# A change to a kernel

A Trainium2 kernel in raw Bass. Each change is traced through the code before it is run; then its result is given, and at the end why.

## The inputs

From the reference program:

~~~python
D_MODEL = 1024
BATCH = 1
SEQ = 2048
DEPTH = 1
CHUNK = 64
CONV_CH = 512
CONV_HEADS = 8
CONV_WIDTH = 31
SSM_CH = 512
SSM_GROUP_CH = 16
SSM_GROUPS = SSM_CH // SSM_GROUP_CH
SSM_STATE = 64
D_MIX = CONV_CH + SSM_CH
D_IN = 2 * CONV_CH + SSM_CH
N_EXPERTS = 64
TOP_K = 8
N_ROUTE_GROUPS = 8
TOPK_ROUTE_GROUPS = 4
D_EXPERT = 256
ROUTED_SCALE = 2.5
MOE_BLOCK = 128
NORM_EPS = 1e-6
kernel_name = 'hymba_conformer_s5_moe_block'
_drawn_inputs = setup_inputs
def setup_inputs(seed: int = 0) -> dict:
    key = jax.random.key(seed)
    ks = iter(jax.random.split(key, 40))
    f32 = jnp.float32
    def nrm(shape, scale):
        return jax.random.normal(next(ks), shape, f32) * scale
    def gain(shape):
        return 1.0 + nrm(shape, 0.05)
    L = DEPTH
    G, P, H = SSM_GROUPS, SSM_STATE, SSM_GROUP_CH
    inp = {}
    inp['x'] = nrm((BATCH, SEQ, D_MODEL), 1.0)
    inp['c'] = nrm((BATCH, D_MODEL), 1.0)
    inp['w_ada'] = nrm((L, D_MODEL, 6 * D_MODEL), D_MODEL ** -0.5)
    inp['b_ada'] = nrm((L, 6 * D_MODEL), 0.02)
    inp['g_pre_mix'] = gain((L, D_MODEL))
    inp['g_post_mix'] = gain((L, D_MODEL))
    inp['w_in'] = nrm((L, D_MODEL, D_IN), D_MODEL ** -0.5)
    inp['conv_w'] = nrm((L, CONV_WIDTH, 1, CONV_CH), CONV_WIDTH ** -0.5)
    inp['conv_b'] = nrm((L, CONV_CH), 0.02)
    inp['conv_ln_g'] = gain((L, CONV_CH))
    inp['conv_ln_b'] = nrm((L, CONV_CH), 0.02)
    inp['ssm_a_re'] = -0.5 + nrm((L, G, P), 0.01)
    inp['ssm_a_im'] = jnp.broadcast_to(jnp.pi * jnp.arange(P, dtype=f32), (L, G, P)) + nrm((L, G, P), 0.01)
    inp['ssm_log_dt'] = jax.random.uniform(next(ks), (L, G), f32, minval=math.log(0.001), maxval=math.log(0.1))
    inp['ssm_b_re'] = nrm((L, G, P, H), (2 * H) ** -0.5)
    inp['ssm_b_im'] = nrm((L, G, P, H), (2 * H) ** -0.5)
    inp['ssm_c_re'] = nrm((L, G, H, P), (2 * P) ** -0.5)
    inp['ssm_c_im'] = nrm((L, G, H, P), (2 * P) ** -0.5)
    inp['ssm_d'] = nrm((L, SSM_CH), 1.0)
    inp['ssm_w_glu'] = nrm((L, SSM_CH, SSM_CH), SSM_CH ** -0.5)
    inp['ssm_b_glu'] = nrm((L, SSM_CH), 0.02)
    inp['g_out_conv'] = gain((L, CONV_CH))
    inp['g_out_ssm'] = gain((L, SSM_CH))
    inp['w_out'] = nrm((L, D_MIX, D_MODEL), D_MIX ** -0.5)
    inp['g_pre_ffn'] = gain((L, D_MODEL))
    inp['g_post_ffn'] = gain((L, D_MODEL))
    inp['w_router'] = nrm((L, D_MODEL, N_EXPERTS), D_MODEL ** -0.5)
    inp['b_router'] = nrm((L, N_EXPERTS), 0.01)
    inp['we_gate'] = nrm((L, N_EXPERTS, D_MODEL, D_EXPERT), D_MODEL ** -0.5)
    inp['we_up'] = nrm((L, N_EXPERTS, D_MODEL, D_EXPERT), D_MODEL ** -0.5)
    inp['we_down'] = nrm((L, N_EXPERTS, D_EXPERT, D_MODEL), D_EXPERT ** -0.5)
    inp['ws_gate'] = nrm((L, D_MODEL, D_EXPERT), D_MODEL ** -0.5)
    inp['ws_up'] = nrm((L, D_MODEL, D_EXPERT), D_MODEL ** -0.5)
    inp['ws_down'] = nrm((L, D_EXPERT, D_MODEL), D_EXPERT ** -0.5)
    return inp
def setup_inputs(seed=0):
    import zlib
    import numpy as np
    out = dict(_drawn_inputs(seed))
    spreads = {}
    factors = {'ssm_a_re': 5.791, 'ssm_b_glu': 2.85}
    for name, (base, spread) in spreads.items():
        noise = np.random.default_rng([zlib.crc32(name.encode()), seed]).standard_normal(out[name].shape)
        drawn = base * np.exp(spread * noise) if base else spread * noise
        out[name] = __import__('jax').numpy.asarray(drawn.astype(out[name].dtype))
    for name, factor in factors.items():
        out[name] = (out[name] * factor).astype(out[name].dtype)
    return out
~~~

## The kernel

This version passes the check below. Parts that the changes do not touch are left out, as marked.

~~~python
from contextlib import ExitStack
import numpy as np
import concourse.bass as bass
from concourse import mybir
ALU = mybir.AluOpType
ACT = mybir.ActivationFunctionType
AX = mybir.AxisListType
F32 = mybir.dt.float32
F32R = mybir.dt.float32r
BF16 = mybir.dt.bfloat16
I32 = mybir.dt.int32
U32 = mybir.dt.uint32
P = 128
T, D = 2048, 1024
KD = D // P
NH = 2
HT = T // NH
TPH = HT // P
NT = T // P
# ... lines 20 to 25 left out
G, HG, S = 32, 16, 64
NPR = G // 2
E, TOPK, NG, TOPG = 64, 8, 8, 4
DE = 256
FE = DE // P
BLK = 128
NB = (T * TOPK + E * (BLK - 1)) // BLK + 1
NB += NB % 2
NROW = NB + 2
NCOL = NB + 4
EPS = 1e-6
AREA = 50104
# ... lines 38 to 43 stand in the diff
        self.eng, self.sem, self.n = eng, sem, 0
    def add(self, ins):
        ins.then_inc(self.sem, 1)
# ... lines 47 to 50 left out
    def do(self, *instructions):
        for ins in instructions:
            self.add(ins)
        self.sync()
def numbered(keys):
    return {k: n for n, k in enumerate(keys)}
def build(nc, A, out):
    ctx = ExitStack()
    with ctx:
        def sb(name, shape, dt=F32):
            return ctx.enter_context(nc.sbuf_tensor(name, shape, dt))
        def sem(name):
            return ctx.enter_context(nc.semaphore(name))
        def dram(name, shape, dt=F32):
            return nc.dram_tensor(name, shape, dt).ap()
        mod_d = dram("mod_d", [6, D])
# ... lines 67 to 69 left out
        x1_d = dram("x1_d", [T, D])
        h2_d = dram("h2_d", [T + BLK, D])
        acc_d = dram("acc_d", [T + BLK, D])
        rows_d = dram("rows_d", [P * NCOL, 2])
        be_d = dram("be_d", [3 * P], I32)
        with nc.sbuf_tensor("arena", [P, AREA], F32) as arena:
            pass
        with ExitStack() as low:
            raw = low.enter_context(nc.sbuf_tensor("raw", [P, 2 * WSLOT], F32))
            whi = low.enter_context(nc.sbuf_tensor("whi", [P, 2 * WSLOT], F32R))
            wlo = low.enter_context(nc.sbuf_tensor("wlo", [P, 2 * WSLOT], F32R))
            with nc.sbuf_tensor("ws_raw", [P, WC], F32) as ws_raw:
                pass
            xhi, xlo = (low.enter_context(nc.sbuf_tensor(n, [P, D], F32R)) for n in ("xhi", "xlo"))
# ... lines 84 to 86 left out
        def cut(n):
# ... lines 88 to 90 left out
            return arena[:, a:a + n]
        big0 = cut(8192)
        us = cut(4096)
        ut = cut(4096)
# ... lines 95 to 104 left out
        UT = ut.rearrange("p (g c) -> p g c", g=G)
        GA = ut.rearrange("p (q i c) -> p q i c", q=CT, i=CH)
# ... lines 107 to 117 left out
        xb = xbr.rearrange("p (s n) -> p s n", s=3)
# ... lines 119 to 135 left out
        st = sb("st", [P, 64])
# ... lines 137 to 139 left out
        seg = bo
        segb = [ytok, ly]
        psm = ctx.enter_context(nc.psum_tensor("psm", [P, 8, 512], F32))
# ... lines 143 to 148 stand in the diff
        s_ada_in0 = sem("ada_in0")
        s_ada_in1 = sem("ada_in1")
        s_small_in = sem("small_in")
# ... lines 152 to 194 left out
        s_h2_ready = sem("h2_ready")
        s_h2_out0 = sem("h2_out0")
        s_h2_out1 = sem("h2_out1")
        s_ws_lo = sem("ws_lo")
        s_xg_in0 = sem("xg_in0")
        s_xg_in1 = sem("xg_in1")
        s_y_act = sem("y_act")
# ... lines 202 to 217 stand in the diff
        s_const_ok = sem("const_ok")
        s_nat_ready = sem("nat_ready")
        s_csig_ok = sem("csig_ok")
# ... lines 221 to 263 left out
        s_whi_ready = sem("whi_ready")
        s_rows_back = sem("rows_back")
        s_fs_ready = sem("fs_ready")
        s_dve_step = sem("dve_step")
        s_v_ready = sem("v_ready")
        s_bn_ready = sem("bn_ready")
        s_row_ready = sem("row_ready")
        s_ro_ready = sem("ro_ready")
# ... lines 272 to 285 stand in the diff
        s_ya_out = sem("ya_out")
        tpk = []
        mmk = []
# ... lines 289 to 333 left out
        wada = [us.rearrange("p (k n) -> p k n", k=KD), ut.rearrange("p (k n) -> p k n", k=KD)]
# ... lines 335 to 339 left out
        first = [(nar[:, 0:S], A["ssm_a_re"][0]), (nar[:, S:P], A["ssm_a_re"][0]),
                 (nai[:, 0:S], A["ssm_a_im"][0]), (nai[:, S:P], A["ssm_a_im"][0]),
                 (ndt[:, 0:1], A["ssm_log_dt"][0].unsqueeze(1)),
# ... lines 343 to 359 left out
        V, SC, TE, PO, SY = nc.vector, nc.scalar, nc.tensor, nc.gpsimd, nc.sync
# ... lines 361 to 364 left out
        ob = ut[:, 0:1024]
        h2b = ut[:, 1024:3072].rearrange("p (s n) -> p s n", s=2)
        junk = ut[:, 3072:4096]
# ... lines 368 to 370 left out
        def cut2(size, shape=None, dt=F32, base=tabs, **kw):
            a = cur[0]
            cur[0] += size
            r = base[:, a:a + size]
            if dt is not F32:
                r = r.bitcast(dt)
            return r.rearrange(shape, **kw) if shape else r
        wr = cut2(512, "p (k e) -> p k e", k=KD)
        scores, biased, bm, rep, pen, rbias = (cut2(64) for _ in range(6))
        v8 = cut2(64, "p (g m) -> p g m", g=NG)
        cmpa, cmpb = (cut2(64, "p (g m) -> p g m", g=NG) for _ in range(2))
        gs, rank, gm, gp, t8 = (cut2(8) for _ in range(5))
        gsum = cut2(8)
        selbf = cut2(512, "p (i e) -> p i e", dt=BF16, i=NT)
        selcum = cut2(544, "p (i e) -> p i e", dt=BF16, i=NT + 1)
        selall = cut2(1024, "p (i e) -> p i e", i=NT)
        gwall = cut2(1024, "p (i e) -> p i e", i=NT)
# ... lines 388 to 400 stand in the diff
        cur[0] = 2816
        W = work
        rinit = cut2(2 * NCOL, "p (b w) -> p b w", base=W, w=2)
        tabl = cut2(2 * NCOL, "p (b w) -> p b w", base=W, w=2)
        pint = cut2(64, dt=I32, base=W)
        bep = cut2(3, base=W)
        bei = cut2(3, dt=I32, base=W)
        bidx = cut2(2, base=W)
        mint = cut2(1, dt=I32, base=W)
        idxg = [cut2(1, dt=U32, base=W) for _ in range(2)]
        nbi = cut2(1, dt=I32, base=W)
        nbm = cut2(1, dt=I32, base=W)
        idxs = cut2(1, dt=U32, base=W)
        assert cur[0] <= 3904, cur[0]
        bof = bo.rearrange("p a n -> p (a n)")
        berow = bof[0:1, 0:3 * P].bitcast(I32)
# ... lines 417 to 419 left out
        n_split, n_come, n_base = (ly[0:1, NROW + n * E:NROW + (n + 1) * E].bitcast(I32) for n in range(3))
        ordi, splits = (ytok[0:1, n * NROW:(n + 1) * NROW].bitcast(I32) for n in range(2))
        xg = [xbr[:, 0:1024], xbr[:, 1024:2048]]
        XH, XL = (a[:, :].rearrange("p (k t) -> p k t", k=KD) for a in (xhi, xlo))
        HH, HL = (a[:, :].rearrange("p (f t) -> p f t", f=FE) for a in (hhi, hlo))
# ... lines 425 to 430 stand in the diff
            if h == 1:
                sgk += [("ln", 0, i) for i in range(TPH)]
# ... lines 433 to 438 left out
        def _(sp):
            for dst, src in first:
                SY.dma_start(dst, src, allow_slow_non_contiguous=True).then_inc(s_par_in, 16)
            for n in range(12):
# ... lines 443 to 447 left out
                if n == 1:
                    for dst, src in small:
                        SY.dma_start(dst, src, allow_slow_non_contiguous=True).then_inc(s_small_in, 16)
                if n >= 1:
                    sp.wait_ge(s_seg_ok, n)
                    SY.dma_start(modf[(n - 1) * 512:n * 512].unsqueeze(0), seg[0:1, (n - 1) % 2, :]).then_inc([s_mod_out0, s_mod_out1][(n - 1) % 2], 16)
            sp.wait_ge(s_seg_ok, 12)
            SY.dma_start(modf[11 * 512:12 * 512].unsqueeze(0), seg[0:1, 1, :]).then_inc(s_mod_out1, 16)
# ... lines 456 to 467 left out
            SY.dma_start(xb[:, 2, :], A["g_pre_mix"][0].partition_broadcast(P)).then_inc(s_rows_in, 16)
            xin = [s_x_in0, s_x_in1, s_x_in2]
            def load_x(n):
# ... lines 471 to 475 left out
                SY.dma_start(xb[:, n % 3, :], x_t[n]).then_inc(xin[n % 3], 16)
# ... lines 477 to 545 left out
            def load_w(base, gate, up, down, number, split=None):
# ... lines 547 to 559 left out
                SY.dma_start(raw[:, bass.ds(base + WG, FE * D)].rearrange("p (k f) -> p k f", k=FE),
                             down.rearrange("(k p) f -> p k f", p=P)).then_inc(s_wdown_in, 16)
            def load_expert(n, number):
                e = sp.value_load(berow[0:1, bass.ds(n + 2 * P, 1)], min_val=0, max_val=E - 1)
                base, split = (n & 1) * WSLOT, None
                if not isinstance(n, int):
                    split, number, base = (sp.value_load(a[:, bass.ds(n, 1)], min_val=m, max_val=t)
                                           for a, m, t in ((n_split, 1, E), (n_come, 16, 16 * E), (n_base, 0, WSLOT)))
                load_w(base, A["we_gate"][0, bass.ds(e, 1)].rearrange("a k f -> (a k) f"),
                       A["we_up"][0, bass.ds(e, 1)].rearrange("a k f -> (a k) f"),
                       A["we_down"][0, bass.ds(e, 1)].rearrange("a k f -> (a k) f"), number, split)
# ... lines 571 to 574 left out
            SY.dma_start(gu[:, :, 0, :], A["ws_gate"][0, 0:D // 2].rearrange("(k p) f -> p k f", p=P)).then_inc(s_ws_in, 16)
            SY.dma_start(gu[:, :, 1, :], A["ws_up"][0, 0:D // 2].rearrange("(k p) f -> p k f", p=P)).then_inc(s_ws_in, 16)
            for w in range(2):
                sp.wait_ge([s_bo_out0, s_bo_out1][w], 16 * (len(bok) // 2))
            def load_tile(i):
# ... lines 580 to 586 left out
                SY.dma_start(xb[:, i % 2, :], x_t[i]).then_inc([s_xs_in0, s_xs_in1][i % 2], 16)
            sp.wait_ge(s_zero_ok, 1)
            SY.dma_start(h2_d[T:T + BLK, :], xb[:, 2, :]).then_inc(s_h2z_out, 16)
            SY.dma_start(acc_d[T:T + BLK, :], xb[:, 2, :]).then_inc(s_h2z_out, 16)
            load_tile(0)
            load_tile(1)
            for i in range(NT):
                sp.wait_ge(s_x1_ready, i + 1)
                SY.dma_start(x1_d[i * P:(i + 1) * P, :], xb[:, i % 2, :]).then_inc([s_x1_out0, s_x1_out1][i % 2], 16)
                sp.wait_ge(s_h2_ready, i + 1)
# ... lines 597 to 599 left out
                if i == 5:
                    sp.wait_ge(s_ws_lo, 1)
                    SY.dma_start(gu[:, :, 0, :], A["ws_gate"][0, D // 2:D].rearrange("(k p) f -> p k f", p=P)).then_inc(s_ws_in, 16)
                    SY.dma_start(gu[:, :, 1, :], A["ws_up"][0, D // 2:D].rearrange("(k p) f -> p k f", p=P)).then_inc(s_ws_in, 16)
# ... lines 604 to 610 left out
            def load_rows(b, w):
                SY.dma_start(xg[w], h2_d[bass.ds(b * BLK, BLK), :]).then_inc([s_xg_in0, s_xg_in1][w], 16)
            def store_y(b, w):
                sp.wait_ge(s_y_act, b + 1)
                SY.dma_start(acc_d[bass.ds(b * BLK, BLK), :], yb[w]).then_inc([s_y_out0, s_y_out1][w], 16)
            def step_rows(b, w):
                sp.wait_ge(s_xt_full, b + 2)
                load_rows(b + 3, 1 - w)
# ... lines 619 to 624 stand in the diff
            load_rows(3, 1)
            step_rows(1, 1)
            with sp.Fori(2, 6, 2) as b:
                step_rows(b, 0)
                step_rows(b + 1, 1)
            sp.wait_ge(s_be_back, 16)
# ... lines 631 to 638 left out
            for i in range(12, 15):
                SY.dma_start(xps[i], x1_d[i * P:(i + 1) * P, :]).then_inc(s_xp_in, 16)
            nexp = sp.value_load(mint[0:1, 0:1], min_val=TOPK, max_val=E)
            with sp.Fori(2, nexp) as n:
                load_expert(n, 0)
            nexp = sp.value_load(mint[0:1, 0:1], min_val=TOPK, max_val=E)
            for i in range(12):
                if i == 0:
                    sp.wait_ge(s_wlo_ready, nexp)
                    sp.wait_ge(s_wlow_ready, nexp)
# ... lines 649 to 668 stand in the diff
                if n >= banks:
                    pe.wait_ge(free, n - banks + 1)
                return ring[n % banks]
# ... lines 672 to 715 left out
            def to_hT(h):
                for i in range(TPH):
                    n = h * TPH + i
                    pe.wait_ge(s_xn_ready, n + 1)
                    for c in range(2):
                        b = take_tp(("hT", h, i, c))
                        for k in range(4):
                            m = TE.transpose(b[:, k * P:(k + 1) * P], xb[:, n % 3, (4 * c + k) * P:(4 * c + k + 1) * P], ident[:, :])
# ... lines 724 to 828 left out
            def turn_h2(i):
                pe.wait_ge(s_h2_ready, i + 1)
# ... lines 831 to 877 left out
            TE.matmul(psm[:, 1, DE:DE + E], oneb[:, :], selcum[:, NT, :], start=True, stop=True).then_inc(s_pos_full, 1)
# ... lines 879 to 952 left out
        def _(act):
            ch = Chain(act, s_act_step)
            act.wait_ge(s_par_in, 16 * NFIRST)
            SC.activation(csig[:, :], ccol[:, :], ACT.Sigmoid).then_inc(s_csig_ok, 1)
            ch.do(SC.activation(ndt[:, 1:2], ndt[:, 0:1], ACT.Exp))
            SC.mul(ndt[:, 2:3], ndt[:, 1:2], 8.0).then_inc(s_dt_ready, 1)
# ... lines 959 to 967 left out
            SC.copy(nden, nar).then_inc(s_nat_trig, 1)
            xin = [s_x_in0, s_x_in1, s_x_in2]
            def to_hT(h):
                def square(n):
# ... lines 972 to 976 left out
                    SC.activation(work[:, 2048:3072], xb[:, n % 3, :], ACT.Square, accum_out=st[:, n:n + 1]).then_inc(s_sq_ready, 1)
                def evac(i):
                    for c in range(2):
                        n = TPN["hT", h, i, c]
                        act.wait_ge(s_tp_full, n + 1)
                        SC.copy(hT[:, 4 * c:4 * c + 4, i * P:(i + 1) * P], tp[n % 2].rearrange("p (k t) -> p k t", k=4)).then_inc(s_tp_free, 1)
# ... lines 983 to 985 left out
                for i in range(TPH):
# ... lines 987 to 990 left out
                    SC.activation(xb[:, n % 3, :], xb[:, n % 3, :], ACT.Copy, scale=st[:, 32 + n:33 + n]).then_inc(s_xr_ready, 1)
# ... lines 992 to 994 left out
            def z_ssm(h):
                for j in range(CH):
                    n = MMN["zs", h, j]
                    act.wait_ge(s_mm_full, n + 1)
                    SC.copy(U[:, :, j, :], mm[n % 2].rearrange("p (g h) -> p g h", g=G)).then_inc(s_mm_free, 1)
            def u_transposed(h):
                for n in range(8):
                    k = TPN["UT", h, n]
                    act.wait_ge(s_tp_full, k + 1)
                    SC.copy(ut[:, n * 512:(n + 1) * 512], tp[k % 2]).then_inc(s_tp_free, 1)
            def z_conv(h):
                for q in range(CT):
                    for b in range(2):
# ... lines 1008 to 1013 left out
                        SC.copy(v[:, q, PAD + b * 512:PAD + (b + 1) * 512], mm[n % 2]).then_inc(s_mm_free, 1)
# ... lines 1015 to 1018 left out
                        SC.activation(sg[k % 2], mm[(n + 1) % 2], ACT.Sigmoid).then_inc(s_mm_free, 1)
            def outputs(h):
                for n in range(8):
# ... lines 1022 to 1024 left out
                    SC.activation(o, mm[k % 2].rearrange("p (g i h) -> p g i h", g=4, i=CH), ACT.Gelu_apprx_tanh).then_inc(s_mm_free, 1)
            def g_transposed(h):
                for q in range(CT):
                    for c in range(2):
# ... lines 1029 to 1031 left out
                        SC.copy(o, tp[n % 2].rearrange("p (i c) -> p i c", i=4)).then_inc(s_tp_free, 1)
            def glu(h):
                for b in range(2):
                    for q in range(CT):
# ... lines 1036 to 1039 left out
                        SC.activation(sg[k % 2], mm[n % 2], ACT.Sigmoid, bias=col[:, 3, q:q + 1]).then_inc(s_mm_free, 1)
            def norm_turns(h):
                for i in range(TPH + 1):
                    if i < TPH:
# ... lines 1044 to 1047 left out
                        SC.copy(ytok[:, :], tp[n % 2]).then_inc(s_tp_free, 1)
                    if i >= 1:
# ... lines 1050 to 1058 left out
                        SC.activation(sg[k % 2], ly[:, :], ACT.Sigmoid).then_inc(s_ly_full, 1)
# ... lines 1060 to 1070 left out
            def square_mix(i):
# ... lines 1072 to 1074 left out
                SC.activation(us[:, 2048:3072], us[:, (i % 2) * 1024:(i % 2 + 1) * 1024], ACT.Square).then_inc(s_sqm_ready, 1)
            square_mix(0)
            for i in range(NT + 2):
                c0 = 16 * (i % 2)
                if i < NT:
# ... lines 1080 to 1083 left out
                    SC.activation(ob, psm[:, 0:2, :].rearrange("p a n -> p (a n)"), ACT.Copy, scale=st[:, c0 + 2:c0 + 3]).then_inc(s_oa_ready, 1)
                if i + 1 < NT:
                    square_mix(i + 1)
                if i >= 2:
# ... lines 1088 to 1090 left out
                    SC.copy(us[:, 3072:4096], psm[:, 2:4, :].rearrange("p a n -> p (a n)")).then_inc(s_h2t_free, 1)
                if i < NT:
# ... lines 1093 to 1095 left out
                    SC.activation(junk, ob, ACT.Square, accum_out=st[:, c0 + 4:c0 + 5]).then_inc(s_so_ready, 1)
                if i >= 2:
# ... lines 1098 to 1100 left out
                    SC.activation(scores, psm[:, 7, 0:E], ACT.Sigmoid).then_inc(s_sc_ready, 1)
                if i in (5, 10, 15):
                    n = i // 5 - 1
                    act.wait_ge(s_ws_in, (32, 64, 80)[n])
                    SC.copy(whi[:, WSLOT + n * WC:WSLOT + (n + 1) * WC], wsr).then_inc(s_ws_hi, 1)
                if i < NT:
                    act.wait_ge(s_x1_ready, i + 1)
                    act.wait_ge(s_so_ready, i + 1)
                    SC.activation(junk, xb[:, i % 2, :], ACT.Square, accum_out=st[:, c0 + 7:c0 + 8]).then_inc(s_s1_ready, 1)
            def rows_high(b):
                act.wait_ge(s_xt_full, b + 1)
                SC.copy(xhi[:, :], psm[:, 2:4, :].rearrange("p a n -> p (a n)")).then_inc(s_xt_high, 1)
            def sig(b):
                act.wait_ge(s_gu_full, b + 1)
                SC.activation(sigb, psm[:, 0, 0:DE], ACT.Sigmoid).then_inc(s_sig_ready, 1)
            def out(b, w, stored=None, added=None):
# ... lines 1117 to 1121 left out
                SC.copy(yb[w], psm[:, 4:6, :].rearrange("p a n -> p (a n)")).then_inc(s_y_act, 1)
            def h_high(b):
                act.wait_ge(s_ht_full, b + 1)
                SC.copy(hhi[:, :], psm[:, 1, 0:DE]).then_inc(s_ht_high, 1)
# ... lines 1126 to 1133 stand in the diff
            def step(b, w):
                sig(b)
                rows_high(b + 1)
                out(b - 1, 1 - w, stored=((b - 1) >> 1) * 16)
                h_high(b)
            def routed_step(b, w, stored=None):
                f = act.value_load(splits[0:1, bass.ds(b - NT, 1)], min_val=0, max_val=1)
                o = act.value_load(ordi[0:1, bass.ds(b - NT, 1)], min_val=1, max_val=E)
                with act.If(f > 0):
                    split_high((o & 1) * WSLOT, (o + 1) * 16)
# ... lines 1144 to 1150 left out
                with act.If(f > 0):
                    split_high_down((o & 1) * WSLOT, (o + 1) * 16)
# ... lines 1153 to 1173 left out
            split_high(WSLOT, 32)
            step(NT, 0)
            split_high_down(WSLOT, 32)
            act.wait_ge(s_br_ready, 1)
            routed_step(NT + 1, 1, stored=NT * 8)
            nb = act.value_load(nbi[0:1, 0:1], min_val=TOPK, max_val=NB)
            with act.Fori(NT + 2, nb + NT, 2) as b:
                routed_step(b, 0)
# ... lines 1182 to 1193 stand in the diff
            tt, ts, stt = V.tensor_tensor, V.tensor_scalar, V.scalar_tensor_tensor
            do, add, sync = ch.do, ch.add, ch.sync
            def got(key):
# ... lines 1197 to 1203 left out
            for mul_, o in ((1.0, nr_), (float(CH), nn)):
                do(ts(nt1, nth, mul_, None, ALU.mult))
                do(ts(nt2, nt1, 1.0 / (2 * np.pi), MAGIC, ALU.mult, ALU.add))
                do(ts(nt2, nt2, MAGIC, None, ALU.subtract))
# ... lines 1208 to 1210 left out
            V.tensor_copy(nt3.rearrange("g (j h) -> g j h", j=CH),
                          nd[:, 0:HG].unsqueeze(1).to_broadcast([G, CH, HG])).then_inc(s_nat_angle, 1)
# ... lines 1213 to 1221 left out
            do(tt(nki, nt1, nt2, ALU.subtract), tt(nkr, nkr, nden, ALU.mult))
# ... lines 1223 to 1231 left out
            def powers():
                do(V.memset(L[:, 0, 0, :], 1.0), V.memset(L[:, 1, 0, :], 0.0), V.memset(last[:, :, :], 0.0))
                t = [PT[0][:, n * G:(n + 1) * G] for n in range(4)]
                for k in range(1, CH + 1):
                    do(tt(t[0], L[:, 0, k - 1], LR_, ALU.mult), tt(t[1], L[:, 1, k - 1], LI_, ALU.mult),
                       tt(t[2], L[:, 0, k - 1], LI_, ALU.mult), tt(t[3], L[:, 1, k - 1], LR_, ALU.mult))
                    do(tt(L[:, 0, k], t[0], t[1], ALU.subtract), tt(L[:, 1, k], t[2], t[3], ALU.add))
# ... lines 1239 to 1246 left out
            def inputs():
                dve.wait_ge(s_small_in, 16 * NSMALL)
                do(ts(X2[0:S], X2[0:S], -1.0, None, ALU.mult))
                kr, ki = (a.unsqueeze(2).to_broadcast([P, G, HG]) for a in (KR, KI))
# ... lines 1251 to 1253 left out
                do(tt(BB1, t[0], t[1], ALU.add), tt(BB2, t[2], t[3], ALU.subtract), V.memset(R[:, :, CH:, :], 0.0))
                do(ts(CN[:, 0, :, S:P], CN[:, 0, :, S:P], -1.0, None, ALU.mult))
                V.tensor_copy(ndt[:, 3:4], ndt[:, 0:1]).then_inc(s_c_ready, 1)
            def input_powers(ks):
                for k in ks:
                    t = [PT[2 * (k % 2)][:, 0:512].rearrange("p (g h) -> p g h", g=G), PT[2 * (k % 2) + 1][:, 0:512].rearrange("p (g h) -> p g h", g=G)]
                    do(tt(t[0], BB1, L[:, 0, k].unsqueeze(2).to_broadcast([P, G, HG]), ALU.mult),
                       tt(t[1], BB2, L[:, 1, k].unsqueeze(2).to_broadcast([P, G, HG]), ALU.mult))
# ... lines 1262 to 1322 left out
            stt(arow, arow, 1.0, xb[:, 2, :], ALU.add, ALU.mult).then_inc(s_arow_ready, 1)
# ... lines 1324 to 1396 left out
            def choose(i):
# ... lines 1398 to 1407 left out
                do(V.tensor_reduce(rank, cmpa, AX.X, ALU.add))
# ... lines 1409 to 1411 left out
                do(tt(b3(bm), b3(biased), gm.unsqueeze(2).to_broadcast([P, NG, 8]), ALU.mult))
                do(tt(b3(bm), b3(bm), gp.unsqueeze(2).to_broadcast([P, NG, 8]), ALU.add))
# ... lines 1414 to 1417 left out
                do(tt(selcum[:, i + 1, :], selcum[:, i, :], selbf[:, i, :], ALU.add), V.tensor_reduce(gsum[:, 0:1], pen, AX.X, ALU.add))
# ... lines 1419 to 1422 left out
            for i in range(NT + 2):
                c0 = 16 * (i % 2)
                if i < NT:
                    dve.wait_ge(s_ss_full, i + 1)
                    ts(st[:, c0:c0 + 2], psm[:, 6, 0:2], 1.0 / CC, EPS, ALU.mult, ALU.add).then_inc(s_ssn_ready, 1)
                    dve.wait_ge(s_ob_full, i + 1)
                    dve.wait_ge(s_oa_ready, i + 1)
                    stt(ob, psm[:, 4:6, :].rearrange("p a n -> p (a n)"), st[:, c0 + 3:c0 + 4], ob, ALU.mult, ALU.add).then_inc(s_o_ready, 1)
                    dve.wait_ge(s_ro_ready, i + 1)
                    stt(ob, ob, st[:, c0 + 6:c0 + 7], rows[:, 0], ALU.mult, ALU.mult).then_inc(s_t_ready, 1)
# ... lines 1433 to 1436 left out
                    stt(h2b[:, i % 2, :], xb[:, i % 2, :], st[:, c0 + 9:c0 + 10], rows[:, 1], ALU.mult, ALU.mult).then_inc(s_ha_ready, 1)
                if i >= 2:
                    choose(i - 2)
                if i in (6, 11, 16):
                    n = i // 5 - 1
                    dve.wait_ge(s_ws_hi, n + 1)
                    tt(wlo[:, WSLOT + n * WC:WSLOT + (n + 1) * WC], wsr, whi[:, WSLOT + n * WC:WSLOT + (n + 1) * WC], ALU.subtract).then_inc(s_ws_lo, 1)
            dve.wait_ge(s_sel_ready, NT)
            def counts():
                dve.wait_ge(s_pos_full, 1)
                do(ts(cnti, psm[:, 1, DE:DE + E], float(BLK - 1), None, ALU.add))
                do(ts(cnti, cnti, 7, None, ALU.arith_shift_right))
                do(V.tensor_copy(nbf, cnti))
                do(V.tensor_tensor_scan(pend, ones64, nbf, 0.0, ALU.mult, ALU.add))
                do(tt(basef, pend, nbf, ALU.subtract), V.tensor_copy(pint, pend))
                do(ts(nbi, pint[:, E - 1:E], 1, None, ALU.add))
                do(ts(nbi, nbi, 1, None, ALU.arith_shift_right))
                do(ts(nbi, nbi, 2.0, None, ALU.mult))
                do(ts(nbm, nbi, -1.0, None, ALU.add))
                do(ts(basef, basef, float(BLK), 1.0, ALU.mult, ALU.add))
                dve.wait_ge(s_rinit_ready, 1)
                for c in range(2):
                    do(ts(cntf, pend, bidx[:, c:c + 1], None, ALU.is_le))
                    do(V.tensor_reduce(bep[:, c:c + 1], cntf, AX.X, ALU.add))
                do(ts(cntf, nbf, 0.5, None, ALU.is_gt))
                do(V.tensor_tensor_scan(cntf, ones64, cntf, 0.0, ALU.mult, ALU.add))
                do(V.tensor_copy(mf, cntf[0:1, E - 1:E]), V.tensor_copy(mint[0:1, :], cntf[0:1, E - 1:E]),
                   ts(nbf, cntf, bidx[:, 0:1], None, ALU.is_le))
                do(V.tensor_reduce(bep[:, 2:3], nbf, AX.X, ALU.add))
                do(ts(bep, bep, float(E - 1), None, ALU.min))
                V.tensor_copy(bei, bep).then_inc(s_cnt_ready, 1)
            def positions():
                do(tt(DD, psm[:, 6:8, :].rearrange("p a (i e) -> p (a i) e", e=E), basef.unsqueeze(1).to_broadcast([P, NT, E]), ALU.add))
                do(tt(DD, DD, selall, ALU.mult))
                for i in range(NT):
                    add(V.max(d8[:, i, :], DD[:, i, :]))
                sync()
# ... lines 1474 to 1487 stand in the diff
                do(tt(news[:, 1:NROW], bef[:, 1:NROW], bef[:, 0:NROW - 1], ALU.not_equal))
                do(V.tensor_tensor_scan(ordf, rone, news, 0.0, ALU.mult, ALU.add))
# ... lines 1490 to 1497 stand in the diff
            def hidden(b, w):
                dve.wait_ge(s_sig_ready, b + 1)
                tt(htmp, psm[:, 0, 0:DE], sigb, ALU.mult).then_inc(s_hm_ready, 1)
                dve.wait_ge(s_hm_ready, b + 1)
                stt(hs, htmp, w, psm[:, 0, DE:2 * DE], ALU.mult, ALU.mult).then_inc(s_h_full, 1)
            def h_low(b):
# ... lines 1504 to 1513 stand in the diff
                rows_low(b + 1)
                h_low(b)
            def routed_step(b):
# ... lines 1517 to 1523 stand in the diff
                step(b)
                steps[b]()
            with dve.Fori(len(steps), NT - 1) as b:
# ... lines 1527 to 1533 stand in the diff
            with dve.Fori(NT + 1, nb + NT) as b:
# ... lines 1535 to 1541 stand in the diff
                    dve.wait_ge(s_xp_in, 16 * (NT - 1))
                if i == NT - 1:
                    dve.wait_ge(s_xp_in, 16 * NT)
                tt(x, x, xps[i], ALU.add).then_inc(s_fo_ready, 1)
        @blk.gpsimd
        def _(pool):
# ... lines 1548 to 1551 left out
            do(PO.affine_select(out=ident[:, :], in_=ident[:, :], compare_op=ALU.not_equal, fill=1.0, base=0, pattern=[[-1, P]], channel_multiplier=1),
               PO.affine_select(out=tri[:, :], in_=tri[:, :], compare_op=ALU.is_gt, fill=0.0, base=0, pattern=[[1, P]], channel_multiplier=-1),
               PO.affine_select(out=sel8[:, :, :], in_=sel8[:, :, :], compare_op=ALU.is_gt, fill=0.0, base=0, pattern=[[1, NG], [-1, NG]], channel_multiplier=0))
            PO.memset(st[:, 63:64], 0.0).then_inc(s_const_ok, 1)
# ... lines 1556 to 1558 left out
            def to_h(h):
                for i in range(TPH):
                    n = h * TPH + i
                    pool.wait_ge(s_sq_ready, n + 1)
                    rsqrt(st[:, 32 + n:33 + n], st[:, 16 + n:17 + n], st[:, n:n + 1], D, s_stat_ready)
# ... lines 1564 to 1566 left out
                    x = xb[:, n % 3, :]
                    do(PO.tensor_tensor(x, x, arow, ALU.mult))
                    PO.tensor_tensor(x, x, brow, ALU.add).then_inc(s_xn_ready, 1)
            def gate(h):
                for q in range(CT):
                    for b in range(2):
# ... lines 1573 to 1576 left out
                        PO.memset(st[:, 62:63], 0.0).then_inc(s_sg_free, 1)
                        PO.memset(st[:, 61:62], 0.0).then_inc(s_v_ready, 1)
# ... lines 1579 to 1583 left out
            def glu(h):
                for b in range(2):
                    for q in range(CT):
# ... lines 1587 to 1590 left out
                        PO.memset(st[:, 62:63], 0.0).then_inc(s_sg_free, 1)
                        PO.memset(st[:, 61:62], 0.0).then_inc(s_bo_full, 1)
            def norm(h):
                def finish(i):
# ... lines 1595 to 1598 left out
                    PO.memset(st[:, 62:63], 0.0).then_inc(s_sg_free, 1)
                    PO.memset(st[:, 61:62], 0.0).then_inc(s_bo_full, 1)
                for i in range(TPH):
                    k = h * TPH + i
                    pool.wait_ge(s_bn_ready, k + 1)
                    do(PO.tensor_scalar(st[:, 48:49], bn[:, 7:8], EPS, None, ALU.add))
                    do(PO.tensor_tensor(st[:, 49:50], st[:, 48:49], mhalf[:, :], ALU.pow))
                    if k:
                        pool.wait_ge(s_tp_full, (TPN["LB", h, i - 1] if i else TPN["LB", 0, TPH - 1]) + 1)
                    PO.tensor_scalar(yn, ytok[:, :], bn[:, 6:7], st[:, 49:50], ALU.subtract, ALU.mult).then_inc(s_yn_ready, 1)
# ... lines 1609 to 1617 left out
            do(PO.memset(xb[:, 2, :], 0.0))
            PO.memset(st[:, 61:62], 0.0).then_inc(s_zero_ok, 1)
            norm(1)
            pool.wait_ge(s_small_in, 16 * NSMALL)
            pool.wait_ge(s_wout_in, 16 * KD)
# ... lines 1623 to 1628 stand in the diff
                for f in range(2):
                    m = PO.tensor_tensor(st[:, c0 + 2 + f:c0 + 3 + f], st[:, c0 + f:c0 + f + 1], mhalf[:, :], ALU.pow)
                    if f == 0:
# ... lines 1632 to 1635 left out
                rsqrt(st[:, c0 + 6:c0 + 7], st[:, c0 + 5:c0 + 6], st[:, c0 + 4:c0 + 5], D, s_ro_ready)
                pool.wait_ge(s_t_ready, i + 1)
                pool.wait_ge([s_xs_in0, s_xs_in1][i % 2], 16 * (i // 2 + 1))
                x = xb[:, i % 2, :]
                PO.tensor_tensor(x, x, ob, ALU.add).then_inc(s_x1_ready, 1)
                pool.wait_ge(s_s1_ready, i + 1)
                rsqrt(st[:, c0 + 9:c0 + 10], st[:, c0 + 8:c0 + 9], st[:, c0 + 7:c0 + 8], D, s_r1_ready)
# ... lines 1643 to 1667 stand in the diff
            def hold():
                PO.tensor_tensor(st[:, 60:61], mhalf[:, :], mhalf[:, :], ALU.add)
            def gather(b, n, w):
                pool.wait_ge(s_xt_full, b - 1)
                PO.tensor_copy(idxg[w], tabl[:, bass.ds(b - NT, 1), 0].bitcast(U32)).then_inc(s_idx_ready, 1)
                pool.wait_ge(s_idx_ready, n)
                hold()
                PO.indirect_dma_start(xg[w], None, h2_d, bass.IndirectOffsetOnAxis(idxg[w], 0)).then_inc([s_xr_in0, s_xr_in1][w], 16)
            def split_low(slot, number):
                pool.wait_ge(s_whi_ready, number)
                PO.tensor_tensor(wlo[:, bass.ds(slot + WG, FE * D)], raw[:, bass.ds(slot + WG, FE * D)],
                                 whi[:, bass.ds(slot + WG, FE * D)], ALU.subtract).then_inc(s_wlow_ready, 1)
            def add_block(b, w):
                PO.tensor_copy(idxs, tabl[:, bass.ds(b - NT, 1), 0].bitcast(U32)).then_inc(s_idy_ready, 1)
# ... lines 1682 to 1684 left out
                PO.indirect_dma_start(acc_d, bass.IndirectOffsetOnAxis(idxs, 0), yb[w], None, compute_op=ALU.add).then_inc(s_ya_out, 16)
            def step(b, w, first=False):
                f = pool.value_load(splits[0:1, bass.ds(b - NT, 1)], min_val=0, max_val=1)
                o = pool.value_load(ordi[0:1, bass.ds(b - NT, 1)], min_val=1, max_val=E)
                gather(b + 3, b - (NT - 4), 1 - w)
                if not first:
                    pool.wait_ge(s_ya_out, (b - (NT + 1)) * 16)
# ... lines 1692 to 1707 stand in the diff
            with pool.Fori(NT + 2, nb + NT, 2) as b:
                step(b, 0)
                step(b + 1, 1)
            nb = pool.value_load(nbi[0:1, 0:1], min_val=TOPK, max_val=NB)
            before = pool.value_load(nbm[0:1, 0:1], min_val=TOPK - 1, max_val=NB)
            pool.wait_ge(s_ya_out, before * 16)
            PO.tensor_tensor(st[:, 59:60], mhalf[:, :], mhalf[:, :], ALU.add).then_inc(s_y_free, 1)
            add_block(nb + (NT - 1), 1)
            pool.wait_ge(s_ya_out, nb * 16)
            PO.tensor_tensor(st[:, 58:59], mhalf[:, :], mhalf[:, :], ALU.add)
            pool.wait_ge(s_xr_in0, nb * 8 + 32)
            PO.tensor_tensor(st[:, 57:58], mhalf[:, :], mhalf[:, :], ALU.add)
            pool.wait_ge(s_xr_in1, nb * 8 + 16)
            PO.tensor_tensor(st[:, 56:57], mhalf[:, :], mhalf[:, :], ALU.add).then_inc(s_y_free, 1)
            for i in range(NT):
                pool.wait_ge(s_fs_ready, i + 1)
                rsqrt(st[:, 32 + i:33 + i], st[:, 16 + i:17 + i], st[:, i:i + 1], D, s_fr_ready)
# ... lines 1725 to 1728 left out
def kernel(**inputs):
# ... lines 1730 to 1739 left out
    out = nc.dram_tensor("out_0_dram", (1, T, D), _mybir.dt.float32, kind="ExternalOutput").ap()
# ... lines 1741 to 1743 left out
~~~

## The check

Each version is built for the chip and then run in the instruction-level simulator with its race detector on. The run must end, and the outputs must be finite and agree with the reference within bounds. A version can fail by a data race, a semaphore race, a deadlock, NaN or inf, wrong values, a read of memory that it has not written, or a refusal by the build. The simulator fills memory that was never written with NaN and refuses most reads of bytes that still belong to an earlier tile. The race detector takes semaphore waits and drains, with what follows from them, as order. Queue order serves between TensorE's matmuls and transposes, except in the row-tile case below; on another engine it does not order a compute instruction's write after an earlier compute instruction's read, whatever the distance. It also counts as data races, when nothing orders them, two engines on one PSUM bank and 32-partition quadrant, reads included; two matmuls from different row tiles of one tiling mode into one bank and quadrant; and two Pool instructions in which different Q7 cores both read or both write the same 16 partitions, the cores being counted from each operand's start partition. A wait on an engine's compute instruction covers its earlier compute instructions. Most reads of SBUF or PSUM bytes last written under another tensor's name are refused, padding included.

## Change 1, to the kernel above

~~~diff
--- before.py
+++ after.py
@@ -38,6 +38,9 @@
 BIG = 1e30
 WG = 2 * KD * DE
 WSLOT = WG + FE * D
+NGC = 4
+GC = WG // NGC
+NSP = NGC + 1
 WC = WSLOT // 3
 class Chain:
     def __init__(self, eng, sem):
@@ -143,6 +146,14 @@
         mm = [psm[:, b, :] for b in (0, 1)]
         tp = [psm[:, b, :] for b in (2, 3)]
         dv = [psm[:, b, :] for b in (4, 5, 6, 7)]
+        s_fin_in0 = sem("fin_in0")
+        s_fin_in1 = sem("fin_in1")
+        s_fin_in2 = sem("fin_in2")
+        s_fin_in3 = sem("fin_in3")
+        s_fin_in4 = sem("fin_in4")
+        s_fin_in5 = sem("fin_in5")
+        s_fin_in6 = sem("fin_in6")
+        s_fin_in7 = sem("fin_in7")
         s_par_in = sem("par_in")
         s_dv_full = sem("dv_full")
         s_seg_ok = sem("seg_ok")
@@ -202,16 +213,13 @@
         s_y_out0 = sem("y_out0")
         s_y_out1 = sem("y_out1")
         s_xt_full = sem("xt_full")
+        s_cnt_ready = sem("cnt_ready")
+        s_be_out = sem("be_out")
         s_be_back = sem("be_back")
         s_xp_in = sem("xp_in")
         s_y_free = sem("y_free")
-        s_fin_in0 = sem("fin_in0")
-        s_fin_in1 = sem("fin_in1")
-        s_fin_in2 = sem("fin_in2")
-        s_fin_out0 = sem("fin_out0")
-        s_fin_out1 = sem("fin_out1")
-        s_fin_out2 = sem("fin_out2")
         s_fo_ready = sem("fo_ready")
+        s_fin_out = sem("fin_out")
         s_tp_free = sem("tp_free")
         s_mm_free = sem("mm_free")
         s_dv_free = sem("dv_free")
@@ -272,14 +280,12 @@
         s_t_ready = sem("t_ready")
         s_r1_ready = sem("r1_ready")
         s_rinit_ready = sem("rinit_ready")
-        s_cnt_ready = sem("cnt_ready")
         s_pay_ready = sem("pay_ready")
         s_hm_ready = sem("hm_ready")
         s_fr_ready = sem("fr_ready")
         s_ft_ready = sem("ft_ready")
         s_pool_step = sem("pool_step")
         s_rinit_out = sem("rinit_out")
-        s_be_out = sem("be_out")
         s_disp_out = sem("disp_out")
         s_idx_ready = sem("idx_ready")
         s_idy_ready = sem("idy_ready")
@@ -388,13 +394,13 @@
         DD = ut[:, 0:1024].rearrange("p (i e) -> p i e", i=NT)
         eqb = ut[:, 1024:2048].rearrange("p (i e) -> p i e", i=NT)
         d8 = cut2(128, "p (i k) -> p i k", i=NT)
-        w8 = cut2(128, "p (i k) -> p i k", i=NT)
         qi = cut2(128, dt=I32)
         bi = cut2(128, dt=I32)
         bf_ = cut2(128)
         qf = cut2(128)
         di = cut2(128, dt=U32)
         pay = cut2(256, "p (n w) -> p n w", n=P)
+        pay4 = pay.rearrange("p (i k) w -> p i k w", i=NT)
         cntf, nbf, pend, basef, ones64 = (cut2(64) for _ in range(5))
         cnti = cut2(64, dt=I32)
         assert cur[0] <= 8192, cur[0]
@@ -425,6 +431,8 @@
         yb = [work[:, 0:1024], xbr[:, 2048:3072]]
         sigb, htmp, hs = (work[:, 1024 + n * DE:1024 + (n + 1) * DE] for n in range(3))
         wsr = ws_raw[:, :]
+        fin = [arena[:, 2 * WSLOT + i * D:2 * WSLOT + (i + 1) * D] for i in range(NT)]
+        fin_in = [s_fin_in0, s_fin_in1, s_fin_in2, s_fin_in3, s_fin_in4, s_fin_in5, s_fin_in6, s_fin_in7]
         xps = [arena[:, i * D:(i + 1) * D] for i in range(12)] + [rows[:, 1], rows[:, 2], work[:, 1792:2816], arena[:, 0:D]]
         sgk, bok = [], []
         for h in range(NH):
@@ -619,6 +627,10 @@
                 store_y(b - 1, 1 - w)
             load_rows(0, 0)
             load_rows(1, 1)
+            sp.wait_ge(s_cnt_ready, 1)
+            SY.dma_start(be_d.rearrange("(t p) -> p t", p=P), bei, allow_slow_non_contiguous=True).then_inc(s_be_out, 16)
+            sp.wait_ge(s_be_out, 16)
+            SY.dma_start(berow, be_d.unsqueeze(0)).then_inc(s_be_back, 16)
             sp.wait_ge(s_xt_full, 1)
             load_rows(2, 0)
             sp.wait_ge(s_xt_full, 2)
@@ -649,20 +661,16 @@
                 SY.dma_start(xps[i], x1_d[i * P:(i + 1) * P, :]).then_inc(s_xp_in, 16)
             nb = sp.value_load(nbi[0:1, 0:1], min_val=TOPK, max_val=NB)
             sp.wait_ge(s_y_free, nb + 1)
-            fin_in = [s_fin_in0, s_fin_in1, s_fin_in2]
-            fin_out = [s_fin_out0, s_fin_out1, s_fin_out2]
-            for i in range(NT + 2):
-                if i < NT:
-                    if i >= 3:
-                        sp.wait_ge(fin_out[i % 3], 16 * (i // 3))
-                    SY.dma_start(xb[:, i % 3, :], acc_d[i * P:(i + 1) * P, :]).then_inc(fin_in[i % 3], 16)
-                if i >= 2:
-                    sp.wait_ge(s_fo_ready, i - 1)
-                    if i == 2:
-                        SY.dma_start(xps[15], x1_d[15 * P:16 * P, :]).then_inc(s_xp_in, 16)
-                    SY.dma_start(out[0, (i - 2) * P:(i - 1) * P, :], xb[:, (i - 2) % 3, :]).then_inc(fin_out[(i - 2) % 3], 16)
-            for w in range(3):
-                sp.wait_ge(fin_out[w], 16 * len(range(w, NT, 3)))
+            for i in range(NT):
+                if i >= 8:
+                    sp.wait_ge(fin_in[i % 8], 16)
+                SY.dma_start(fin[i], acc_d[i * P:(i + 1) * P, :]).then_inc(fin_in[i % 8], 16)
+            for i in range(NT):
+                sp.wait_ge(s_fo_ready, i + 1)
+                SY.dma_start(out[0, i * P:(i + 1) * P, :], fin[i]).then_inc(s_fin_out, 16)
+                if i == 0:
+                    SY.dma_start(xps[15], x1_d[15 * P:16 * P, :]).then_inc(s_xp_in, 16)
+            sp.wait_ge(s_fin_out, 16 * NT)
         @blk.tensor
         def _(pe):
             def take(ring, n, full, free, banks):
@@ -1126,8 +1134,8 @@
             def split_high(slot, number):
                 act.wait_ge(s_wgate_in, number)
                 act.wait_ge(s_wup_in, number)
-                for c in range(2):
-                    SC.copy(whi[:, bass.ds(slot + c * WC, WC)], raw[:, bass.ds(slot + c * WC, WC)]).then_inc(s_whi_ready, 1)
+                for c in range(NGC):
+                    SC.copy(whi[:, bass.ds(slot + c * GC, GC)], raw[:, bass.ds(slot + c * GC, GC)]).then_inc(s_whi_ready, 1)
             def split_high_down(slot, number):
                 act.wait_ge(s_wdown_in, number)
                 SC.copy(whi[:, bass.ds(slot + WG, WC)], raw[:, bass.ds(slot + WG, WC)]).then_inc(s_whi_ready, 1)
@@ -1182,12 +1190,11 @@
                 routed_step(b + 1, 1)
             nb = act.value_load(nbi[0:1, 0:1], min_val=TOPK, max_val=NB)
             out(nb + (NT - 1), 1, added=act.value_load(nbm[0:1, 0:1], min_val=TOPK - 1, max_val=NB))
-            fin_in = [s_fin_in0, s_fin_in1, s_fin_in2]
             for i in range(NT):
-                act.wait_ge(fin_in[i % 3], 16 * (i // 3 + 1))
+                act.wait_ge(fin_in[i % 8], 16 * (i // 8 + 1))
                 if i:
                     act.wait_ge(s_fs_ready, i)
-                SC.activation(yb[0], xb[:, i % 3, :], ACT.Square, accum_out=st[:, i:i + 1]).then_inc(s_fs_ready, 1)
+                SC.activation(yb[0], fin[i], ACT.Square, accum_out=st[:, i:i + 1]).then_inc(s_fs_ready, 1)
         @blk.vector
         def _(dve):
             ch = Chain(dve, s_dve_step)
@@ -1474,14 +1481,14 @@
             def weights(k):
                 do(tt(eqb, DD, d8[:, :, k:k + 1].to_broadcast([P, NT, E]), ALU.is_equal))
                 do(tt(eqb, eqb, gwall, ALU.mult))
-                do(V.tensor_reduce(w8[:, :, k], eqb, AX.X, ALU.add))
+                V.tensor_reduce(pay4[:, :, k, 1], eqb, AX.X, ALU.add).then_inc(s_pay_ready, 1)
+                dve.wait_ge(s_pay_ready, k + 1)
             def addresses():
                 d = d8.rearrange("p i k -> p (i k)")
                 do(ts(qi, d, -1.0, None, ALU.add))
                 do(ts(bi, qi, 7, None, ALU.arith_shift_right), ts(qi, qi, BLK - 1, None, ALU.bitwise_and))
                 do(V.tensor_copy(bf_, bi), V.tensor_copy(qf, qi))
                 do(stt(di, qf, float(NCOL), bf_, ALU.mult, ALU.add))
-                V.tensor_copy(pay[:, :, 1], w8.rearrange("p i k -> p (i k)")).then_inc(s_pay_ready, 1)
             def block_rows():
                 dve.wait_ge(s_be_back, 16)
                 do(V.tensor_copy(bef, berow[0:1, 0:NROW]), V.memset(rone, 1.0), V.memset(news[:, 0:1], 1.0))
@@ -1490,8 +1497,11 @@
                 do(ts(bef, ordf, mf, None, ALU.is_lt), ts(rone, ordf, mf, None, ALU.min))
                 do(tt(bef, bef, news, ALU.mult), V.tensor_copy(ordi, rone))
                 V.tensor_copy(splits, bef).then_inc(s_br_ready, 1)
-            steps = [counts, positions, lambda: [weights(k) for k in range(4)], lambda: [weights(k) for k in range(4, 8)],
-                     addresses, block_rows]
+            counts()
+            positions()
+            addresses()
+            weights(0)
+            steps = [lambda k=k: weights(k) for k in range(1, TOPK)] + [block_rows]
             def rows_low(b):
                 dve.wait_ge(s_xt_high, b + 1)
                 tt(xlo[:, :], psm[:, 2:4, :].rearrange("p a n -> p (a n)"), xhi[:, :], ALU.subtract).then_inc(s_xt_ready, 1)
@@ -1504,10 +1514,10 @@
                 dve.wait_ge(s_ht_high, b + 1)
                 tt(hlo[:, :], psm[:, 1, 0:DE], hhi[:, :], ALU.subtract).then_inc(s_ht_ready, 1)
             def split_low(slot, number):
-                for c in range(2):
+                for c in range(NGC):
                     dve.wait_ge(s_whi_ready, number + c + 1)
-                    m = tt(wlo[:, bass.ds(slot + c * WC, WC)], raw[:, bass.ds(slot + c * WC, WC)],
-                           whi[:, bass.ds(slot + c * WC, WC)], ALU.subtract)
+                    m = tt(wlo[:, bass.ds(slot + c * GC, GC)], raw[:, bass.ds(slot + c * GC, GC)],
+                           whi[:, bass.ds(slot + c * GC, GC)], ALU.subtract)
                 m.then_inc(s_wlo_ready, 1)
             def step(b, w=1.0):
                 hidden(b, w)
@@ -1517,7 +1527,7 @@
                 f = dve.value_load(splits[0:1, bass.ds(b - NT, 1)], min_val=0, max_val=1)
                 o = dve.value_load(ordi[0:1, bass.ds(b - NT, 1)], min_val=1, max_val=E)
                 with dve.If(f > 0):
-                    split_low((o & 1) * WSLOT, o * 3)
+                    split_low((o & 1) * WSLOT, o * NSP)
                 step(b, tabl[:, bass.ds(b - NT, 1), 1])
             rows_low(0)
             for b in range(len(steps)):
@@ -1527,7 +1537,7 @@
                 step(b)
             split_low(0, 0)
             step(NT - 1)
-            split_low(WSLOT, 3)
+            split_low(WSLOT, NSP)
             step(NT, tabl[:, 0, 1:2])
             dve.wait_ge(s_br_ready, 1)
             nb = dve.value_load(nbi[0:1, 0:1], min_val=TOPK, max_val=NB)
@@ -1535,7 +1545,7 @@
                 routed_step(b)
             for i in range(NT):
                 dve.wait_ge(s_fr_ready, i + 1)
-                x = xb[:, i % 3, :]
+                x = fin[i]
                 stt(x, x, st[:, 32 + i:33 + i], rows[:, 3], ALU.mult, ALU.mult).then_inc(s_ft_ready, 1)
                 dve.wait_ge(s_ft_ready, i + 1)
                 if i == 0:
@@ -1623,6 +1633,16 @@
             for k in range(KD):
                 PO.tensor_scalar(wout[:, k, :], wout[:, k, :], gout[:, k:k + 1], None, ALU.mult).then_inc(s_wout_ready, 1)
             pool.wait_ge(s_row_ready, 1)
+            do(PO.iota(rinit[:, :, 0].bitcast(I32), pattern=[[0, NCOL]], base=T, channel_multiplier=1),
+               PO.memset(rinit[:, :, 1], 0.0),
+               PO.iota(bidx.bitcast(I32), pattern=[[P, 2]], base=0, channel_multiplier=1),
+               PO.iota(n_split, pattern=[[1, E]], base=-1, channel_multiplier=0),
+               PO.iota(n_come, pattern=[[16, E]], base=0, channel_multiplier=0),
+               PO.iota(n_base, pattern=[[0, E // 2], [WSLOT, 2]], base=0, channel_multiplier=0),
+               PO.iota(pay[:, :, 0].bitcast(I32).rearrange("p (i k) -> p i k", i=NT), pattern=[[P, NT], [0, TOPK]], base=0, channel_multiplier=1))
+            do(PO.tensor_copy(bidx, bidx.bitcast(I32)))
+            PO.memset(st[:, 61:62], 0.0).then_inc(s_rinit_ready, 1)
+            PO.dma_start(rows_d.rearrange("(p b) w -> p b w", p=P), rinit).then_inc(s_rinit_out, 16)
             for i in range(NT):
                 c0 = 16 * (i % 2)
                 pool.wait_ge(s_ssn_ready, i + 1)
@@ -1643,25 +1663,12 @@
                 pool.wait_ge(s_ha_ready, i + 1)
                 h2 = h2b[:, i % 2, :]
                 PO.tensor_tensor(h2, h2, rows[:, 2], ALU.add).then_inc(s_h2_ready, 1)
-            pool.wait_ge(s_h2_ready, NT)
-            do(PO.iota(rinit[:, :, 0].bitcast(I32), pattern=[[0, NCOL]], base=T, channel_multiplier=1),
-               PO.memset(rinit[:, :, 1], 0.0),
-               PO.iota(bidx.bitcast(I32), pattern=[[P, 2]], base=0, channel_multiplier=1),
-               PO.iota(n_split, pattern=[[1, E]], base=-1, channel_multiplier=0),
-               PO.iota(n_come, pattern=[[16, E]], base=0, channel_multiplier=0),
-               PO.iota(n_base, pattern=[[0, E // 2], [WSLOT, 2]], base=0, channel_multiplier=0))
-            do(PO.tensor_copy(bidx, bidx.bitcast(I32)))
-            PO.memset(st[:, 61:62], 0.0).then_inc(s_rinit_ready, 1)
-            PO.dma_start(rows_d.rearrange("(p b) w -> p b w", p=P), rinit).then_inc(s_rinit_out, 16)
-            pool.wait_ge(s_cnt_ready, 1)
-            PO.dma_start(be_d.rearrange("(t p) -> p t", p=P), bei, allow_slow_non_contiguous=True).then_inc(s_be_out, 16)
-            pool.wait_ge(s_be_out, 16)
-            PO.dma_start(berow, be_d.unsqueeze(0)).then_inc(s_be_back, 16)
-            pool.wait_ge(s_pay_ready, 1)
-            do(PO.iota(pay[:, :, 0].bitcast(I32).rearrange("p (i k) -> p i k", i=NT), pattern=[[P, NT], [0, TOPK]], base=0, channel_multiplier=1))
             pool.wait_ge(s_rinit_out, 16)
-            for n in range(NT * TOPK):
-                PO.indirect_dma_start(rows_d, bass.IndirectOffsetOnAxis(di[:, n:n + 1], 0), pay[:, n, :], None).then_inc(s_disp_out, 16)
+            for k in range(TOPK):
+                pool.wait_ge(s_pay_ready, k + 1)
+                for i in range(NT):
+                    n = i * TOPK + k
+                    PO.indirect_dma_start(rows_d, bass.IndirectOffsetOnAxis(di[:, n:n + 1], 0), pay[:, n, :], None).then_inc(s_disp_out, 16)
             pool.wait_ge(s_disp_out, 16 * NT * TOPK)
             PO.dma_start(tabl, rows_d.rearrange("(p b) w -> p b w", p=P)).then_inc(s_rows_back, 16)
             pool.wait_ge(s_rows_back, 16)
@@ -1692,16 +1699,16 @@
                     PO.tensor_tensor(st[:, 59:60], mhalf[:, :], mhalf[:, :], ALU.add).then_inc(s_y_free, 1)
                 add_block(b - 1, 1 - w)
                 with pool.If(f > 0):
-                    split_low((o & 1) * WSLOT, (o + 1) * 3)
+                    split_low((o & 1) * WSLOT, (o + 1) * NSP)
             gather(NT, 1, 0)
             gather(NT + 1, 2, 1)
-            split_low(0, 3)
+            split_low(0, NSP)
             gather(NT + 2, 3, 0)
             for w in range(2):
                 pool.wait_ge([s_y_out0, s_y_out1][w], NT * 8)
             PO.tensor_tensor(st[:, 58:59], mhalf[:, :], mhalf[:, :], ALU.add).then_inc(s_y_free, 1)
             gather(NT + 3, 4, 1)
-            split_low(WSLOT, 6)
+            split_low(WSLOT, 2 * NSP)
             pool.wait_ge(s_br_ready, 1)
             step(NT + 1, 1, first=True)
             nb = pool.value_load(nbi[0:1, 0:1], min_val=TOPK, max_val=NB)
~~~

### Trace

1. The hunks in order.
   - Constants `NGC=4`, `GC=1024`, `NSP=5`.
   - Semaphores: eight `s_fin_in*`, one `s_fin_out`; `s_cnt_ready` and `s_be_out` only move.
   - `w8` goes; `pay4` is a view of `pay`.
   - `fin` is sixteen tiles in `arena`.
   - SP takes over the `be_d` round trip and has a new final loop.
   - ACT and DVE split the gate/up weights in four pieces; ACT squares `fin[i]`.
   - DVE `weights(k)` writes `pay4` and increments `s_pay_ready`; `counts`, `positions`, `addresses` and `weights(0)` run before `rows_low(0)`; `steps` has eight entries.
   - Pool moves the iotas and the `rinit` DMA ahead of its tile loop, dispatches by k, and uses `NSP`.

2. Split pieces. `WG = 2*8*256 = 4096`, so four pieces of 1024 cover gate and up, and the down piece is `FE*D = 2048 = WC`. ACT gives `s_whi_ready` 1 to 4, then 5, for expert 0. DVE `split_low(0, 0)` waits 1, 2, 3, 4; Pool `split_low(0, NSP)` waits 5. Expert 1: DVE waits 6 to 9, Pool 10. For o = 2, DVE starts from 10 and Pool waits 15. At the last expert, index E-1 = 63 at most, DVE starts from 315 and Pool waits 320. The counts agree. `s_wlo_ready` still rises once per expert, the unit of the printed waits on `nexp`.

3. `fin`. `WSLOT = 6144`, so tile 0 starts at 12288 and tile 15 ends at 28672, inside `arena` (50104) and inside the `whi` and `wlo` addresses that follow `raw`. Are those still read by PE? The loads follow `s_y_free >= nb + 1`; Pool's final adds come after ACT's final evacuation of the PE output. The DMA writes and later reads use the `arena` name. Tile 8 reuses `fin_in[0]` only after 16 has arrived, and ACT waits 16 for tile 0, 32 for tile 8. DVE reaches tile i through `s_fs_ready` and `s_fr_ready`; the store waits `s_fo_ready >= i + 1`. All 16 stores are covered by `16 * NT`.

4. `xps[15]` shares `arena[:, 0:D]` with `xps[0]`. Its load follows `s_fo_ready >= 1`, which is DVE's last read of `xps[0]`. That overlap is closed.

5. Pool's early iotas. `pay[:, :, 0]` and `pay4[:, :, k, 1]` are interleaved but disjoint words. `n = i*8 + k` matches `(i k)`: k = 0 covers 0, 8, ..., 120; k = 3 starts at 3; k = 7 ends at 127. `NCOL = 196`, so `rinit` is `work[2816:3208]`; the producers that used those columns earlier are partly left out, and the printed wait is `s_row_ready`. `rinit` reaches DRAM before any scatter through `s_rinit_out >= 16`. No fault can be established here from printed lines.

6. `be_d` on SP. `s_cnt_ready` comes from DVE before block 0 and needs no SP block load, so there is no cycle in the printed part. SP waits 16 on `s_be_out` before reading back, which the Trainium skill (DMA: Bandwidth & Descriptors) requires, since two DMAs on one queue are not ordered. `berow` is in `bo`, whose stores SP waited for earlier.

7. DVE's reordering. `counts` reads PSUM bank 1 after `s_pos_full`; `positions` reads banks 6 and 7. The next hidden-state transpose into bank 1 needs `s_h_full`, which DVE gives later, so that reader is safe. The last step runs `block_rows` after step 7; `Fori(8, 15)` continues. Pool's eighth `s_pay_ready` comes after step 6.

8. What bytes do the early calls write? `DD = ut[:, 0:1024]`, the same bytes as `ob`. For tile 15, Pool reads `ob` before `s_x1_ready` 16, and ACT's square of `ob` gives `s_so_ready`. ACT passes both before the score of `choose(15)`, so `DD` is ordered after them.

9. `eqb = ut[:, 1024:2048]`, while `h2b = ut[:, 1024:3072]` in two slots. Thus `eqb` is exactly `h2b[:, 0, :]`. Tile 14 is the last in slot 0: DVE and Pool write it, and its value must go to `h2_d` by DMA; `s_h2_out0` is the slot-0 completion semaphore. The store lines themselves, 597 to 599, are left out. What makes DVE wait for tile 14's store before `do(tt(eqb, DD, ...))`?

10. Before the change, `weights(0)` ran after `step(2)`. That step was preceded by `rows_low(0)`, waiting for `s_xt_high`, which needs `s_xt_full`, produced from a block loaded out of `h2_d` by SP. A correct load needs the h2 stores of its own rows complete; if SP waits for all the h2 stores before its first load, the old path carried the DMA completion to DVE.

11. After the change, DVE does `dve.wait_ge(s_sel_ready, NT)`, then `counts`: `s_pos_full`, `s_rinit_ready`, own-chain waits. `positions` and `addresses` have only own-chain waits, and `weights(0)` has none before its first write. `s_rinit_ready` is now raised before the tile loop. `s_pos_full` is a PE increment on a count of selections; PE's printed input for the h2 turns is `s_h2_ready`, the data being ready, not its store finished.

12. Could slot reuse supply the wait? Tile 14 itself needs tile 12's store; tile 15 uses slot 1 and needs tile 13's. No tile 16 exists to wait for slot 0 at 128. The choices at trips 16 and 17 process scores and do not reuse `h2b`. SP may know that tile 14 has landed, but no printed signal goes from SP to DVE before `weights(0)`; `s_be_back` is first waited in `block_rows`, much later. The DMA can be finished in time and is still unordered for the detector.

13. Other users of `ut`: `junk` at 3072 is not touched by `DD` or `eqb`. Slot 1, 2048 to 3072, is not written by these calls either. The hazard is limited to tile 14's source row block and the first `eqb` write.

14. Weighing. Split counts, final tiles and dispatch indices hold together. The removed delay in front of `weights(0)` leaves a DMA read of `h2b` slot 0 against a DVE write of `eqb`, on every schedule and before any block is computed. A hidden wait could help if DVE, or an engine whose signals it waits for, waited for tile 14's store, and no printed line suggests it. The forecast is a data race.

Verdict before the run: it fails with a data race (chance of passing: 15 in 100).

### Result

The version failed with a data race.

~~~text
RaceCondition: Single-core race (core 0)
WRITE(arena) without proper synchronization with prior op READ(arena) that updates h2_out0 to 128, but this WRITE only waited on h2_out0 >= 112. The prior op is SDMA packets on HWDGE queue of SP (qSPDynamicHW) engines 0,1,2,3,4,5,6,7,8,9,10,11,12,13,14,15 (#226 on engine 0).
Prior Instruction I-485 :  SP DMACopy wait:S[h2_ready]>=15 out=[dt.float32@h2_d_set+1835008:[[1024, 128], [1, 1024]]] in=[dt.float32@arena_set+13312:[[50104, 128], [1, 1024]]] queue=qSPDynamicHW mode=Copy oob_is_err=True cce_op=AluOpType.bypass single_packet=False ant_dge_precooked=True  update:S[h2_out0]+=16
Current Instruction I-8470 : DVE TensorTensor wait:S[dve_step]>=1218 out=[dt.float32@arena_set+13312:[[50104, 128], [1, 1024]]] in=[dt.float32@arena_set+12288:[[50104, 128], [1, 1024]], dt.float32@arena_set+28816:[[50104, 128], [8, 16], [0, 64]]] op=AluOpType.is_equal  update:S[dve_step]++1
~~~

## Trying a fix

Steps 9 to 11 found this fault. The prior op, `I-485`, stores tile 14 from `arena` column 13312 and raises `h2_out0` to 128; `I-8470` is the first `is_equal` of `weights(0)`, writing `eqb` on the same bytes after only 112. DVE needs the eighth count of 16.

~~~diff
--- before.py
+++ after.py
@@ -1501,4 +1501,5 @@
             positions()
             addresses()
+            dve.wait_ge(s_h2_out0, 16 * (NT // 2))
             weights(0)
             steps = [lambda k=k: weights(k) for k in range(1, TOPK)] + [block_rows]
~~~

Slot 0 holds eight tiles, so 16 * 8 = 128 covers every store's read of it, and `eqb` ends where slot 1 begins. SP issues tile 14's store on `s_h2_ready` alone, before its wait for `s_cnt_ready`, so the new wait closes no cycle. Later `weights` calls inherit it. The risk is a second fault further on: the dispatch order, SP's `be_d` trip or the sixteen `fin` tiles, none of which the failing run had reached in full. Chance of passing: 82 in 100.

The patched version passed the check.

The run confirms that DVE lacked slot 0's full count; it was not repeated on a chip. The try's "on `s_h2_ready` alone" is too strong: in SP's program order `s_x1_ready` is waited for as well, and lines 597 to 599 and 604 to 610 are left out. That the new wait closes no cycle is shown by the run, which ended. The wait at 128 orders tile 14's store before `eqb` is written, so it cures the fault. It gives up only the overlap of `weights(0)` with that store, and the early dispatch stays. It could also stand before `counts()`, where it would hold back more work.

## Why change 1 failed

The rule comes from the message: a compute instruction's write of bytes that an earlier DMA reads must be ordered after that read by what the detector takes as order (waits and drains, with what follows from them); here the count that the message names is `h2_out0` at 128. Before the change, `weights(0)` ran in `steps[2]`, after waits on blocks loaded from `h2_d`; those likely carried the completion of the stores to DVE, though the SP waits are left out.

A chip is exposed too: the Trainium skill (DMA: Bandwidth & Descriptors) says that only the full 16 shows completion, and its overview calls unsynchronised access a real hazard. A late store would send comparison values into `h2_d`. Whether timing would hit it is not run.

The trace in hindsight. The forecast of a data race was right. Steps 9 to 12 decided it, and they hold. Step 13 draws the hazard too narrowly: the second write of `weights(0)`, `do(tt(eqb, eqb, gwall, ALU.mult))`, follows the first with no wait on `s_h2_out0` either, so it is just as unordered against the store. Step 9 took the store and its semaphore from left-out lines, step 10 inferred the old protection through SP, and step 12 guessed the slot-reuse wait. The message confirms the store, its semaphore and the inherited 112; it does not show the old path itself. It also settles step 12's doubt about a hidden SP signal. Step 5's question about earlier users of `work[2816:3208]` was left open; the patched version keeps that placement and passes.

To carry over. When a computation is moved ahead of the waits that used to precede it, check each scratch alias for a DMA or an engine that may still be using it, especially the last tile of each slot, which no later reuse waits for.
